# A change to a kernel

A Trainium2 kernel in raw Bass. Each change is traced through the code before it is run; then its result is given, and at the end why.

## The inputs

From the reference program:

~~~python
D_MODEL = 1024
BATCH = 1
SEQ = 256
DEPTH = 2
N_MIXERS = 2
N_ATTN_LAYERS = (DEPTH + 1) // 2
N_SGU_LAYERS = DEPTH // 2
N_HEADS = 16
N_KV_HEADS = 4
HEAD_DIM = 64
Q_PER_KV = N_HEADS // N_KV_HEADS
WINDOW = 128
BLOCK = 128
Q_DIM = N_HEADS * HEAD_DIM
KV_DIM = N_KV_HEADS * HEAD_DIM
QKV_DIM = Q_DIM + 2 * KV_DIM
ALIBI_MAX_BIAS = 8.0
CHUNK = 128
SGU_HALF = 3 * D_MODEL
N_SGU_GROUPS = 8
SGU_GROUP_DIM = SGU_HALF // N_SGU_GROUPS
D_FF = 2816
CONV_WIDTH = 3
EPS = 1e-6
DEPTH_2 = 1
D_SSM = D_MODEL
SSM_HEAD_DIM = 64
SSM_HEADS = D_SSM // SSM_HEAD_DIM
SSM_GROUPS = 2
SSM_STATE = 128
CONV_WIDTH_2 = 5
D_XBC = D_SSM + 2 * SSM_GROUPS * SSM_STATE
ATTN_HEAD_DIM = 64
ATTN_HEADS = D_MODEL // ATTN_HEAD_DIM
ATTN_KV_HEADS = 4
D_ATTN = ATTN_HEADS * ATTN_HEAD_DIM
D_KV = ATTN_KV_HEADS * ATTN_HEAD_DIM
D_MIX = D_SSM + D_ATTN
D_FF_2 = 4 * D_MODEL
IN_SIZES = (D_SSM, D_XBC, 2 * SSM_HEADS, D_ATTN, D_KV, D_KV)
D_IN = sum(IN_SIZES)
_drawn_inputs = setup_inputs
def setup_inputs(seed=0):
    out = dict(first_inputs(seed))
    for name, value in second_inputs(seed + 1).items():
        if name != "x":
            out[name + "_2"] = value
    return out
def setup_inputs(seed=0):
    import zlib
    import numpy as np
    out = dict(_drawn_inputs(seed))
    spreads = {}
    factors = {'sgu_ln_g': 3.365,
     'sgu_ln_b': 8.0,
     'ffn_conv_b': 3.192,
     'conv_b_2': 8.0,
     'd_skip_2': 5.5,
     'ssm_norm_2': 2.898,
     'attn_sink_2': 8.0,
     'norm_mlp_post_2': 3.059}
    for name, (base, spread) in spreads.items():
        noise = np.random.default_rng([zlib.crc32(name.encode()), seed]).standard_normal(out[name].shape)
        drawn = base * np.exp(spread * noise) if base else spread * noise
        out[name] = __import__('jax').numpy.asarray(drawn.astype(out[name].dtype))
    for name, factor in factors.items():
        out[name] = (out[name] * factor).astype(out[name].dtype)
    return out
~~~

## The kernel

This version passes the check below. Parts that the changes do not touch are left out, as marked.

~~~python
import math
from collections import namedtuple
import concourse.bass as bass
import numpy as np
from concourse import mybir
F32 = mybir.dt.float32
F32R = mybir.dt.float32r
ACT = mybir.ActivationFunctionType
ALU = mybir.AluOpType
AX = mybir.AxisListType
P = 128
SEQ = 256
TT = SEQ // P
D = 1024
KT = D // P
EPS = 1e-6
HEADS, KV_HEADS, DH = 16, 4, 64
# ... lines 18 to 21 left out
FT = 2816 // P
SG = 3072
SGT = SG // P
SGC = SG // 512
GROUPS = 8
XT = 1536 // P
MT = 4096 // P
RING = 6
UNIT = 1024
N_QKV1 = 0
N_WO1 = N_QKV1 + QT + KVT + 2
N_FFN0 = N_WO1 + KT
N_SGV = N_FFN0 + 3 * FT
N_SGU = N_SGV + 4 * SGC
N_SGO = N_SGU + SGT
N_FFN1 = N_SGO + SGT
N_XBC = N_FFN1 + 3 * FT
N_QKV2 = N_XBC + XT
# ... lines 40 to 47 left out
C_XBC = C_CONV + 2 * FT * 4
C_LN = C_XBC + XT * 6
COLS = C_LN + SGT * 2
M_SINK1, M_SINK2, M_BV, M_DTB, M_ALOG, M_SKIP, M_BS, MISC = np.cumsum(
    [0, HEADS, HEADS, KV_HEADS * DH, 2 * HEADS, 2 * HEADS, HEADS, GROUPS * P]).tolist()
# ... lines 53 to 59 stand in the diff
        return nc.alloc_semaphore(name)
    def signals(prefix, names):
        return namedtuple(prefix, names)(*(sem(f"{prefix}_{name}") for name in names.split()))
    raw = sb("raw", [P, RING, UNIT])
# ... lines 64 to 66 left out
    a_hi = sb("a_hi", [P, 2 * KT, SEQ], F32R)
    a_lo = sb("a_lo", [P, 2 * KT, SEQ], F32R)
    cols = sb("cols", [P, COLS])
    misc = sb("misc", [P, MISC])
    tab = sb("tab", [P, TABLES])
    row = sb("row", [P, 2, D])
    wdt = sb("wdt", [P, KT, 32])
    wdt_hi = sb("wdt_hi", [P, KT, 32], F32R)
    wdt_lo = sb("wdt_lo", [P, KT, 32], F32R)
    st = sb("st", [P, 96])
    pad = sb("pad", [P, 2, SEQ + 4])
    arena = sb("arena", [P, 16640])
    ps = nc.alloc_psum_tensor("ps", [P, 8, 512], F32)
    def cut(at, *shape):
        n = math.prod(shape)
        assert at + n <= 16640
        v = arena[:, at:at + n]
        if len(shape) == 1:
            return v
        names = "abcd"[:len(shape)]
        return v.rearrange(f"p ({' '.join(names)}) -> p {' '.join(names)}",
                           **{k: s for k, s in zip(names[1:], shape[1:])})
    ident, le, gt, ge, lt, one = (tab[:, o:o + P] for o in (T_ID, T_LE, T_GT, T_GE, T_LT, T_ONE))
    ybuf = cut(0, TT, D)
    junk = cut(2048, D)
    raw_loaded = [sem(f"raw_loaded{s}") for s in range(RING)]
# ... lines 93 to 101 stand in the diff
        if n >= RING:
            act.wait_ge(unit_used, n - RING + 1 + RING * i)
        act.activation(w_hi[:, s, :], raw[:, s, :], ACT.Copy).then_inc(hi_done, 1)
    def lo_of(dve, n, i=0):
        s = n % RING
        dve.wait_ge(hi_done, n + 1 + RING * i)
        dve.tensor_tensor(w_lo[:, s, :], raw[:, s, :], w_hi[:, s, :].bitcast(F32),
                          ALU.subtract).then_inc(lo_done, 1)
    act_at, dve_at = [0], [0]
    def hi_to(act, n):
        while act_at[0] <= min(n, UNITS - 1):
            hi_of(act, act_at[0])
            act_at[0] += 1
    def lo_to(dve, n):
        while dve_at[0] <= min(n, UNITS - 1):
            lo_of(dve, dve_at[0])
            dve_at[0] += 1
    def three(pe, o, l_hi, l_lo, r_hi, r_lo, first, last):
# ... lines 120 to 137 stand in the diff
                mm = three(pe, o[tt], a_hi[:, k0 + k, t], a_lo[:, k0 + k, t],
                           w_hi[:, s, c], w_lo[:, s, c], k0 + k == 0, k0 + k == KT - 1)
        mm.then_inc(unit_used, 1)
    def accumulate(pe, n, slot, first, last, i=0):
        s = n % RING
        pe.wait_ge(lo_done, n + 1 + RING * i)
        for tt in range(TT):
            t = slice(tt * P, (tt + 1) * P)
            for a, b, f, z in ((a_hi, w_hi, first, False), (a_hi, w_lo, False, False),
                               (a_lo, w_hi, False, last)):
                for c in range(2):
                    mm = pe.matmul(ps[:, 2 * tt + c, :], a[:, slot, t],
                                   b[:, s, c * 512:(c + 1) * 512], start=f, stop=z)
        mm.then_inc(unit_used, 1)
    pre_sems = signals("pre", "sum mean root inv scaled turned hi lo")
    post_sems = signals("post", "sum mean root inv scaled turned hi lo")
    add_sems = signals("update", "biased term added")
    Norm = namedtuple("Norm", "n sum mean root inv scaled turned hi lo")
    Update = namedtuple("Update", "n post pre biased term added")
    def turn_pe(pe, q):
        for tt in range(TT):
            pe.wait_ge(q.scaled, TT * q.n + tt + 1)
            for k in range(KT):
                o = turned(k)[:, tt * P:(tt + 1) * P]
                mm = pe.transpose(o, ybuf[:, tt, k * P:(k + 1) * P], ident)
            mm.then_inc(q.turned, 1)
    def norm_act(act, q, view, done, c0):
        for tt in range(TT):
            act.wait_ge(*done(tt))
            if tt:
                act.wait_ge(q.sum, TT * q.n + tt)
            act.activation(junk[:, :], view(tt), ACT.Square,
                           accum_out=st[:, c0 + tt:c0 + tt + 1]).then_inc(q.sum, 1)
        act.wait_ge(q.mean, q.n + 1)
        act.activation(st[:, c0 + 4:c0 + 6], st[:, c0 + 2:c0 + 4], ACT.Sqrt).then_inc(q.root, 1)
    def norm_dve(dve, q, c0, width=D):
# ... lines 174 to 180 left out
        for tt in range(TT):
# ... lines 182 to 187 left out
    def halves_act(act, q, g):
        act.wait_ge(q.turned, TT * (q.n + 1))
        for k in range(KT):
            if k >= 4:
                act.wait_ge(q.lo, KT * q.n + k - 3)
            act.activation(a_hi[:, k, :], turned(k), ACT.Copy, scale=gain(g, k)).then_inc(q.hi, 1)
    def halves_dve(dve, q, g):
        dve.wait_ge(q.turned, TT * (q.n + 1))
        for k in range(KT):
            dve.wait_ge(q.hi, KT * q.n + k + 1)
            dve.scalar_tensor_tensor(a_lo[:, k, :], turned(k), gain(g, k),
                                     a_hi[:, k, :].bitcast(F32), ALU.mult,
                                     ALU.subtract).then_inc(q.lo, 1)
    def update(n, pre):
# ... lines 202 to 235 stand in the diff
    F_CV, F_GL, F_PR = cut(3072, 2, SEQ), cut(3584, 2, SEQ), cut(4096, 2, SEQ)
    def ffn_sems(name):
        return signals(name, "copied conv gelu product hi lo")
    def f_g(n0, t):
        return n0 + 3 * t - 1 if t else n0
    def f_out(n0, t):
        return n0 + 3 * FT - 1 if t == FT - 1 else n0 + 4 + 3 * t
    def ffn_in_pe(pe, f, n0, t, i=0, first=False):
        b = t % 2
        if not first:
# ... lines 246 to 256 stand in the diff
        with pe.Fori(0, (FT - 2) // 2) as i:
            for t in (2, 3):
                ffn_in_pe(pe, f, n0, t, i)
                pe.wait_ge(f.lo, t + 2 * i)
                accumulate(pe, f_out(n0, t - 1), KT + (t - 1) % 2, False, False, i)
        pe.wait_ge(f.lo, FT)
        accumulate(pe, f_out(n0, FT - 1), KT + (FT - 1) % 2, False, True)
    def ffn_act_step(act, f, n0, t, i, split):
        b = t % 2
# ... lines 266 to 272 stand in the diff
            act.wait_ge(f.product, t - 1 + 2 * i)
        act.activation(F_GL[:, b, :], F_CV[:, b, :], ACT.Gelu_apprx_tanh).then_inc(f.gelu, 1)
        split(1)
        act.wait_ge(f.product, t + 1 + 2 * i)
        if t >= 2:
            act.wait_ge(unit_used, f_out(n0, t - 2) + 1 + RING * i)
        act.activation(a_hi[:, KT + b, :], F_PR[:, b, :], ACT.Copy).then_inc(f.hi, 1)
        split(2)
    def ffn_dve_step(dve, f, n0, layer, t, i, split):
# ... lines 282 to 288 left out
        dve.tensor_scalar(F_CV[:, b, :], pad[:, b, 0:SEQ], col(0), col(3), ALU.mult,
                          ALU.add).then_inc(f.conv, 1)
        for k in (1, 2):
            dve.wait_ge(f.conv, 3 * t + k + 6 * i)
            dve.scalar_tensor_tensor(F_CV[:, b, :], pad[:, b, k:k + SEQ], col(k), F_CV[:, b, :],
                                     ALU.mult, ALU.add).then_inc(f.conv, 1)
        split(0)
# ... lines 296 to 302 stand in the diff
        dve.tensor_tensor(a_lo[:, KT + b, :], F_PR[:, b, :], a_hi[:, KT + b, :].bitcast(F32),
                          ALU.subtract).then_inc(f.lo, 1)
    def ffn_run(eng, step, half_of, half_to, at, n0):
# ... lines 306 to 312 left out
    def ffn_act(act, f, n0):
        ffn_run(act, lambda t, i, s: ffn_act_step(act, f, n0, t, i, s), hi_of, hi_to, act_at, n0)
    def ffn_dve(dve, f, n0, layer):
# ... lines 316 to 326 stand in the diff
        for j in range(QKT):
            lo_to(dve, n0 + j + 5)
            dve.wait_ge(unit_used, n0 + j + 1)
# ... lines 330 to 336 stand in the diff
            if biased:
                dve.tensor_tensor(A_V[:, tt, :], ps[:, 2 + tt, 0:256], misc[:, M_BV:M_BV + 256],
                                  ALU.add).then_inc(v_out, 1)
            else:
                dve.tensor_copy(A_V[:, tt, :], ps[:, 2 + tt, 0:256]).then_inc(v_out, 1)
        lo_to(dve, n0 + QKT + 1 + RING)
# ... lines 343 to 352 left out
    def attn_pe(pe, q, first, busy=None):
        seen, at, width = attn_plan(first)
        def scores(g):
            half = slice(64 * (g % 2), 64 * (g % 2) + 64)
            for r in range(REP):
                if g >= 1:
                    pe.wait_ge(q.biased, REP * (g - 1) + r + 1)
                for b in range(TT):
                    keys = seen[b]
                    mm = pe.matmul(ps[:, r, at[b]:at[b] + P * len(keys)],
# ... lines 363 to 366 left out
        def turn(g, r):
# ... lines 368 to 371 left out
            for j in range(width // P):
                mm = pe.transpose(ps[:, 4 + r % 2, j * P:(j + 1) * P],
                                  A_S[:, g % 2, r, j * P:(j + 1) * P], ident)
            mm.then_inc(q.turned, 1)
        def values(g, r):
# ... lines 377 to 381 left out
            for b in range(TT):
                for j, kb in enumerate(seen[b]):
                    c = at[b] + j * P
                    o = (r % 2) * SEQ + b * P
                    mm = pe.matmul(ps[half, 6 + r // 2, o:o + P],
# ... lines 387 to 404 left out
    def attn_act(act, q, first):
        seen, at, width = attn_plan(first)
# ... lines 407 to 426 left out
    def attn_dve(dve, q, first, m_sink):
        seen, at, width = attn_plan(first)
        dist = tab[:, T_D1:T_D1 + width] if first else tab[:, T_D2:T_D2 + width]
        def maxima(g):
# ... lines 431 to 447 left out
            two = lambda k: stat(k).rearrange("p (b r) -> p b r", b=TT)
# ... lines 449 to 464 left out
        for g in range(KV_HEADS):
# ... lines 466 to 468 left out
            for r in (0, 2):
                dve.wait_ge(q.turned, REP * g + r + 1)
                dve.tensor_copy(A_PT[:, 0, 0:width], ps[:, 4, 0:width]).then_inc(q.copied_even, 1)
            dve.wait_ge(q.hi, g + 1)
            half = slice(64 * (g % 2), 64 * (g % 2) + 64)
            t = KT + REP * (g // 2)
            dve.tensor_tensor(a_lo[half, t:t + REP, :],
                              ps[half, 6:8, :].rearrange("p a (b c) -> p (a b) c", b=2),
# ... lines 477 to 502 stand in the diff
        pe.wait_ge(g_sem.masked, 1)
# ... lines 504 to 512 stand in the diff
        for p in range(3):
            for k in range(2):
                features(pe, N_SGU + 2 * p + k, ps[:, 4 + p, k * SEQ:(k + 1) * SEQ])
        with pe.Fori(0, SGT // 6 - 1) as i:
            for p in range(3, 6):
                pe.wait_ge(g_sem.u, p - 2 + 3 * i)
                for k in range(2):
                    features(pe, N_SGU + 2 * p + k, ps[:, 4 + p % 3, k * SEQ:(k + 1) * SEQ], i)
# ... lines 521 to 540 stand in the diff
                       ACT.Copy).then_inc(g_sem.rows_out, 1)
        hi_to(act, N_SGV + 5)
        for c in range(SGC):
            hi_to(act, N_SGV + 4 * c + 8)
            for tt in range(TT):
                act.wait_ge(unit_used, N_SGV + 4 * c + 4)
# ... lines 547 to 550 left out
        def moments():
            act.wait_ge(g_sem.stat, 2)
            for tt in range(TT):
# ... lines 554 to 560 stand in the diff
            act.activation(lns[:, L_ROOT:L_ROOT + 2], lns[:, L_VAR:L_VAR + 2], ACT.Sqrt).then_inc(g_sem.root, 1)
        def pair(p, i, split):
            split(0)
            act.wait_ge(unit_used, N_SGU + 2 * p + 2 + 6 * i)
            dst = G_U[:, 2 * p:2 * p + 2, :] if isinstance(i, int) else G_U[:, bass.ds(2 * p + 6 * i, 2), :]
# ... lines 566 to 570 left out
        moments()
        with act.Fori(0, SGT // 6 - 1) as i:
            for p in range(3, 6):
# ... lines 574 to 606 stand in the diff
        dve.wait_ge(g_sem.v, 2 * SGC)
        dve.tensor_reduce(lns[:, L_TOT:L_TOT + 2], lns[:, L_SUM:L_SUM + 12].rearrange("p (a b) -> p a b", a=2),
                          AX.X, ALU.add).then_inc(g_sem.stat, 1)
        dve.wait_ge(g_sem.stat, 1)
        dve.tensor_scalar(lns[:, L_NEG:L_NEG + 2], lns[:, L_TOT:L_TOT + 2], -1.0 / SG, None,
                          ALU.mult).then_inc(g_sem.stat, 1)
# ... lines 613 to 617 left out
        dve.tensor_scalar(lns[:, L_VAR:L_VAR + 2], lns[:, L_VSUM:L_VSUM + 2], 1.0 / SG, EPS,
                          ALU.mult, ALU.add).then_inc(g_sem.stat, 1)
# ... lines 620 to 622 left out
        dve.tensor_tensor(lns[:, L_SHIFT:L_SHIFT + 2], lns[:, L_INV:L_INV + 2], lns[:, L_NEG:L_NEG + 2],
                          ALU.mult).then_inc(g_sem.stat, 1)
        with dve.Fori(0, SGT // 6 - 1) as i:
# ... lines 626 to 664 stand in the diff
            pool.tensor_tensor(G_AFF[:, b, :], G_AFF[:, b, :], misc[:, M_BS + g * P:M_BS + (g + 1) * P],
                               ALU.add).then_inc(g_sem.affine, 1)
        pool.wait_ge(g_sem.rows_out, 1)
        for j in range(SGT):
            affine(j)
    S_X, S_B, S_F = cut(6144, TT, D), cut(8192, TT, 256), cut(8704, 4, SEQ)
    S_XD, S_XDD, S_ST = cut(9728, 2, 512), cut(10752, 512), cut(11264, 2, 512)
    S_E, S_LA, S_CB, S_T = cut(12288, 4, 512), cut(14336, 2, 512), cut(15360, 2, 2, P), cut(15872, 512)
    S_CV, S_SL = cut(12288, 2, SEQ), cut(12800, 2, SEQ)
    S_Z = cut(6144, TT, D)
# ... lines 675 to 682 stand in the diff
                pe.wait_ge(x_sem.moved, j - 1)
            for tt in range(TT):
                mm = pe.transpose(ps[:, 6 + j % 2, tt * P:(tt + 1) * P],
                                  xbc_dst(j)[:, tt * P:(tt + 1) * P], ident)
            mm.then_inc(x_sem.turned, 1)
# ... lines 688 to 694 stand in the diff
    def xbc_act(act):
        def move(j):
            act.wait_ge(x_sem.turned, j + 1)
            dst = S_X[:, :, j * P:(j + 1) * P] if j < 8 else S_B[:, :, (j - 8) * P:(j - 7) * P]
            act.activation(dst, ps[:, 6 + j % 2, 0:SEQ].rearrange("p (a b) -> p a b", a=TT),
                           ACT.Copy).then_inc(x_sem.moved, 1)
        for j in range(XT):
            hi_to(act, N_XBC + j + 5)
# ... lines 703 to 709 stand in the diff
            if 2 <= j < 8:
                act.wait_ge(x_sem.turned, j - 1)
            act.activation(xbc_dst(j), S_CV[:, j % 2, :], ACT.Silu).then_inc(x_sem.silu, 1)
        move(XT - 3)
    def xbc_dve(dve):
        for j in range(XT):
# ... lines 716 to 723 left out
            for k in range(1, 5):
                dve.wait_ge(x_sem.conv, 5 * j + k)
                dve.scalar_tensor_tensor(S_CV[:, b, :], pad[:, b, k:k + SEQ], cols[:, c + k:c + k + 1],
                                         S_CV[:, b, :], ALU.mult, ALU.add).then_inc(x_sem.conv, 1)
    dts = sb("dts", [P, 12, 64])
    ex = sb("ex", [P, 4, HEADS])
    ea = sb("ea", [P, 32])
    d_sem = signals("dt", "w_loaded w_hi w_lo product step exp ln a sums decay")
    V_A, V_NEG, V_E, V_U, V_L, V_D, V_EQ, V_D2, V_RD, V_T, V_DT, V_DA = range(12)
    def dt_pe(pe):
        pe.wait_ge(d_sem.w_lo, 1)
        for tt in range(TT):
            t = slice(tt * P, (tt + 1) * P)
            for k in range(KT):
                mm = three(pe, ps[:, 0, 32 * tt:32 * tt + 32], a_hi[:, k, t], a_lo[:, k, t],
                           wdt_hi[:, k, :], wdt_lo[:, k, :], k == 0, k == KT - 1)
        mm.then_inc(d_sem.product, 1)
    def dt_sums_pe(pe):
        pe.wait_ge(d_sem.step, 12)
        da = dts[:, V_DA, :].rearrange("p (a b) -> p a b", a=TT)
        for n, (m, c, d) in enumerate(((gt, 0, 0), (lt, 1, 1), (ge, 0, 1), (le, 1, 0))):
            mm = pe.matmul(ps[:, 0, 128 + 16 * n:144 + 16 * n], m, da[:, c, 16 * d:16 * d + 16],
                           start=True, stop=True)
        mm.then_inc(d_sem.sums, 1)
    def dt_act(act):
        act.wait_ge(d_sem.step, 2)
        act.activation(dts[:, V_E, :], dts[:, V_NEG, :], ACT.Exp).then_inc(d_sem.exp, 1)
        act.activation(ea[:, :], misc[:, M_ALOG:M_ALOG + 32], ACT.Exp).then_inc(d_sem.exp, 1)
        act.wait_ge(d_sem.step, 3)
        act.activation(dts[:, V_L, :], dts[:, V_U, :], ACT.Ln).then_inc(d_sem.ln, 1)
    def decay_act(act):
        act.wait_ge(d_sem.sums, 1)
        act.activation(ex[:, :, :].rearrange("p a b -> p (a b)"), ps[:, 0, 128:192], ACT.Exp).then_inc(d_sem.decay, 1)
    def dt_dve(dve):
        v = lambda k: dts[:, k, :]
        two = lambda k: v(k).rearrange("p (a b) -> p a b", a=TT)
        row32 = lambda t, o: t[:, o:o + 32].rearrange("p (a b) -> p a b", a=1).to_broadcast([P, TT, 32])
        step = [0]
        def then(ins):
            ins.then_inc(d_sem.step, 1)
            step[0] += 1
            dve.wait_ge(d_sem.step, step[0])
        dve.wait_ge(d_sem.product, 1)
        then(dve.tensor_tensor(two(V_A), ps[:, 0, 0:64].rearrange("p (a b) -> p a b", a=TT), row32(misc, M_DTB), ALU.add))
        then(dve.scalar_tensor_tensor(v(V_NEG), v(V_A), -1.0, v(V_A), ALU.mult, ALU.min))
        dve.wait_ge(d_sem.exp, 2)
        then(dve.tensor_scalar(v(V_U), v(V_E), 1.0, None, ALU.add))
        then(dve.tensor_scalar(v(V_D), v(V_U), 1.0, None, ALU.subtract))
        then(dve.tensor_scalar(v(V_EQ), v(V_U), 1.0, None, ALU.is_equal))
        then(dve.tensor_tensor(v(V_D2), v(V_D), v(V_EQ), ALU.add))
        then(dve.reciprocal(v(V_RD), v(V_D2)))
        then(dve.tensor_tensor(v(V_T), v(V_E), v(V_RD), ALU.mult))
        dve.wait_ge(d_sem.ln, 1)
# ... lines 777 to 794 left out
    def ssd_pe(pe):
        def diff(b):
# ... lines 797 to 799 left out
            for h in range(4):
                mm = pe.matmul(ps[:, 4 + b % 2, h * P:(h + 1) * P], S_LA[:, b % 2, h * P:(h + 1) * P],
# ... lines 802 to 810 left out
        def diagonal(j):
# ... lines 812 to 817 left out
            for h in range(4):
                o = (4 * q + h) * DH
                for d in range(2):
                    mm = pe.matmul(ps[:, c, o:o + DH], S_E[:, (2 * j + d) % 4, h * P:(h + 1) * P],
# ... lines 822 to 923 left out
        for tt in range(TT):
            dve.tensor_tensor(ybuf[:, tt, :], ybuf[:, tt, :], S_Z[:, tt, :], ALU.mult).then_inc(z_sem.gated, 1)
    M_PR, M_RL = cut(3072, 3, SEQ), cut(3840, 3, SEQ)
    m_sem = signals("mlp", "relu square hi lo")
    def m_up(t):
        return N_MLP + 2 * t - 1 if t else N_MLP
    def m_down(t):
        return N_MLP + 2 * MT - 1 if t == MT - 1 else N_MLP + 2 + 2 * t
    def mlp_in_pe(pe, t, i=0):
        if t >= 3:
# ... lines 934 to 941 stand in the diff
            accumulate(pe, m_down(t - 1), KT + (t - 1) % 3, t == 1, False)
        with pe.Fori(0, (MT - 5) // 3) as i:
            for t in (5, 6, 7):
                mlp_in_pe(pe, t, i)
                pe.wait_ge(m_sem.lo, t + 3 * i)
                accumulate(pe, m_down(t - 1), KT + (t - 1) % 3, False, False, i)
        pe.wait_ge(m_sem.lo, MT)
        accumulate(pe, m_down(MT - 1), KT + (MT - 1) % 3, False, True)
    def mlp_act(act):
        def step(t, i, split):
# ... lines 952 to 958 stand in the diff
                act.wait_ge(unit_used, m_down(t - 3) + 1 + RING * i)
            act.activation(a_hi[:, KT + t % 3, :], M_PR[:, t % 3, :], ACT.Copy).then_inc(m_sem.hi, 1)
            split(1)
        mlp_steps(act, step, hi_of, hi_to, act_at)
    def mlp_dve(dve):
        def step(t, i, split):
            dve.wait_ge(m_sem.relu, t + 1 + 3 * i)
# ... lines 966 to 984 left out
    first, mix = Norm(0, *pre_sems), Norm(5, *pre_sems)
    updates = [update(n, Norm(k, *pre_sems)) for n, k in enumerate((1, 2, 3, 4, 6, 7))]
    ffn = [ffn_sems("ffn0"), ffn_sems("ffn1")]
    at1, at2 = attn_sems("attn1"), attn_sems("attn2")
    x_rows = x_in.rearrange("(t p) d -> p t d", p=P)
    with nc.Block() as block:
        @block.sync
        def _(sp):
# ... lines 993 to 998 stand in the diff
                    sp.dma_start(raw[:, s, :], w[bass.ds(i * RING + RING + s, 1)].rearrange("a p n -> p (a n)")
                                 ).then_inc(raw_loaded[s], 16)
# ... lines 1001 to 1044 stand in the diff
            update_act(act, updates[0], N_FFN0 - 1, 1, True)
            act.wait_ge(pad_ready, 1)
            ffn_act(act, ffn[0], N_FFN0)
            update_act(act, updates[1], N_SGV - 1, 2, False)
# ... lines 1049 to 1063 left out
            update_act(act, updates[4], N_MLP - 1, 5, False)
            mlp_act(act)
            update_act(act, updates[5], UNITS - 1, None, False)
        @block.vector
# ... lines 1068 to 1078 stand in the diff
            ffn_dve(dve, ffn[0], N_FFN0, 0)
            update_dve(dve, updates[1], N_SGV - 1, 2, 2, None)
            sgu_dve(dve)
            update_dve(dve, updates[2], N_FFN1 - 1, 3, 3, None)
# ... lines 1083 to 1092 left out
            attn_dve(dve, at2, False, M_SINK2)
            lo_to(dve, N_MLP - 1)
            update_dve(dve, updates[4], N_MLP - 1, 5, 5, None)
            mlp_dve(dve)
# ... lines 1097 to 1106 stand in the diff
                accumulate(pe, N_WO1 + k, KT + k, k == 0, k == KT - 1)
            turn_pe(pe, updates[0].pre)
            ffn_pe(pe, ffn[0], N_FFN0, updates[0].pre)
            turn_pe(pe, updates[1].pre)
            sgu_pe(pe, updates[1].pre)
            turn_pe(pe, updates[2].pre)
            ffn_pe(pe, ffn[1], N_FFN1, updates[2].pre)
            turn_pe(pe, updates[3].pre)
# ... lines 1115 to 1121 stand in the diff
            ssd_pe(pe)
            z_pe(pe)
            turn_pe(pe, mix)
            ready(pe, mix)
            attn_pe(pe, at2, False)
            pe.wait_ge(at2.lo, KV_HEADS)
# ... lines 1128 to 1141 left out
def as_tokens(m, width):
    k, n = m.shape
    nk = UNIT // width
# ... lines 1145 to 1161 left out
    before = np.where(f > p, p + P - f, FAR)
# ... lines 1163 to 1178 left out
def layouts(v):
# ... lines 1180 to 1205 left out
    cols = np.concatenate([*(tiles(g) for g in gains), tiles(bq[:D][order]), tiles(bq[D:D + 256]), conv, xc, ln], 1)
    misc = np.concatenate([v["attn_sinks"][0], v["attn_sink_2"][0], bq[D + 256:], v["dt_bias_2"].ravel(),
# ... lines 1208 to 1211 left out
    wdt = dt.reshape(KT, P, 32).transpose(1, 0, 2)
    arrays = dict(w=w, x=v["x"][0], cols=cols, misc=misc, tables=tables(), rows=rows, ws=ws, wdt=wdt)
    return {k: np.ascontiguousarray(a) for k, a in arrays.items()}
~~~

## The check

Each version is built for the chip and then run in the instruction-level simulator with its race detector on. The run must end, and the outputs must be finite and agree with the reference within bounds. A version can fail by a data race, a semaphore race, a deadlock, NaN or inf, wrong values, a read of memory that it has not written, or a refusal by the build. The simulator fills memory that was never written with NaN and refuses most reads of bytes that still belong to an earlier tile. The race detector takes semaphore waits and drains, with what follows from them, as order. Queue order serves between TensorE's matmuls and transposes, except in the row-tile case below; on another engine it does not order a compute instruction's write after an earlier compute instruction's read, whatever the distance. It also counts as data races, when nothing orders them, two engines on one PSUM bank and 32-partition quadrant, reads included; two matmuls from different row tiles of one tiling mode into one bank and quadrant; and two Pool instructions in which different Q7 cores both read or both write the same 16 partitions, the cores being counted from each operand's start partition. A wait on an engine's compute instruction covers its earlier compute instructions. Most reads of SBUF or PSUM bytes last written under another tensor's name are refused, padding included.

## Change 1, to the kernel above

~~~diff
--- before.py
+++ after.py
@@ -53,7 +53,7 @@
 T_ID, T_LE, T_GT, T_GE, T_LT, T_ONE, T_D1, T_D2, TABLES = np.cumsum(
     [0, P, P, P, P, P, P, 3 * P, 4 * P]).tolist()
 FAR = 1e30
-def build(nc, w, x_in, cols_in, misc_in, tables_in, rows_in, ws_in, wdt_in, out):
+def build(nc, w, x_in, cols_in, misc_in, tables_in, rows_in, ws_in, wdt_in, out, debug=None):
     def sb(name, shape, dt=F32):
         return nc.alloc_sbuf_tensor(name, shape, dt)
     def sem(name):
@@ -93,9 +93,11 @@
     hi_done = sem("hi_done")
     lo_done = sem("lo_done")
     unit_used = sem("unit_used")
-    x_loaded, const_loaded, ws_loaded = sem("x_loaded"), sem("const_loaded"), sem("ws_loaded")
+    x_loaded, ident_loaded, cols_loaded = sem("x_loaded"), sem("ident_loaded"), sem("cols_loaded")
+    const_loaded, ws_loaded = sem("const_loaded"), sem("ws_loaded")
     row_loaded = [sem("row_loaded0"), sem("row_loaded1")]
     out_done, pad_ready = sem("out_done"), sem("pad_ready")
+    dumped = sem("dumped")
     def hi_of(act, n, i=0):
         s = n % RING
         act.wait_ge(raw_loaded[s], 16 * (n // RING + 1) + 16 * i)
@@ -120,18 +122,22 @@
         pe.matmul(o, l_hi, r_hi, start=first, stop=False)
         pe.matmul(o, l_hi, r_lo, start=False, stop=False)
         return pe.matmul(o, l_lo, r_hi, start=False, stop=last)
-    def features(pe, n, o, i=0):
+    def features(pe, n, o, i=0, pre=None):
         s = n % RING
         pe.wait_ge(lo_done, n + 1 + RING * i)
         for k in range(KT):
+            if pre is not None:
+                pe.wait_ge(pre.lo, KT * pre.n + k + 1)
             c = slice(k * P, (k + 1) * P)
             mm = three(pe, o, w_hi[:, s, c], w_lo[:, s, c], a_hi[:, k, :], a_lo[:, k, :],
                        k == 0, k == KT - 1)
         mm.then_inc(unit_used, 1)
-    def tokens(pe, n, o, k0, nk, width, i=0):
+    def tokens(pe, n, o, k0, nk, width, i=0, pre=None):
         s = n % RING
         pe.wait_ge(lo_done, n + 1 + RING * i)
         for k in range(nk):
+            if pre is not None:
+                pe.wait_ge(pre.lo, KT * pre.n + k0 + k + 1)
             c = slice(k * width, (k + 1) * width)
             for tt in range(TT):
                 t = slice(tt * P, (tt + 1) * P)
@@ -202,34 +208,44 @@
         return Update(n, Norm(n, *post_sems), pre, *add_sems)
     acc = [ps[:, 2 * tt:2 * tt + 2, :].rearrange("p a b -> p (a b)") for tt in range(TT)]
     def update_act(act, u, n_last, g, bias):
+        hi_to(act, n_last + RING - 1)
         if bias:
             norm_act(act, u.post, lambda tt: ybuf[:, tt, :], lambda tt: (u.biased, tt + 1), 0)
         else:
-            norm_act(act, u.post, lambda tt: acc[tt], lambda tt: (unit_used, n_last + 1), 0)
-        hi_to(act, n_last + RING)
+            norm_act(act, u.post, lambda tt: acc[tt],
+                     lambda tt: (u.term, TT * u.n + 1) if tt else (unit_used, n_last + 1), 0)
         if g is None:
             return
         norm_act(act, u.pre, lambda tt: x[:, tt, :], lambda tt: (u.added, TT * u.n + tt + 1), 8)
         halves_act(act, u.pre, g)
     def update_dve(dve, u, n_last, g, r, bias):
+        lo_to(dve, n_last + RING - 1)
+        dve.wait_ge(row_loaded[r % 2], 16 * (r // 2 + 1))
+        dve.wait_ge(unit_used, n_last + 1)
         if bias is not None:
-            dve.wait_ge(unit_used, n_last + 1)
             dve.wait_ge(row_loaded[bias % 2], 16 * (bias // 2 + 1))
             for tt in range(TT):
                 dve.tensor_tensor(ybuf[:, tt, :], acc[tt], row[:, bias % 2, :],
                                   ALU.add).then_inc(u.biased, 1)
+            for tt in range(TT):
+                dve.wait_ge(u.post.sum, TT * u.n + tt + 1)
+                dve.tensor_tensor(ybuf[:, tt, :], ybuf[:, tt, :], row[:, r % 2, :],
+                                  ALU.mult).then_inc(u.term, 1)
+        else:
+            for n, tt in enumerate((1, 0)):
+                if n:
+                    dve.wait_ge(u.post.sum, TT * u.n + 1)
+                dve.tensor_tensor(ybuf[:, tt, :], acc[tt], row[:, r % 2, :], ALU.mult).then_inc(u.term, 1)
         norm_dve(dve, u.post, 0)
-        dve.wait_ge(row_loaded[r % 2], 16 * (r // 2 + 1))
+        dve.wait_ge(u.term, TT * (u.n + 1))
         for tt in range(TT):
-            dve.scalar_tensor_tensor(ybuf[:, tt, :], ybuf[:, tt, :] if bias is not None else acc[tt],
-                                     st[:, 6 + tt:7 + tt], row[:, r % 2, :], ALU.mult,
-                                     ALU.mult).then_inc(u.term, 1)
-            dve.wait_ge(u.term, TT * u.n + tt + 1)
-            dve.tensor_tensor(x[:, tt, :], x[:, tt, :], ybuf[:, tt, :], ALU.add).then_inc(u.added, 1)
+            if debug is not None and u.n:
+                dve.wait_ge(dumped, 16 * u.n)
+            dve.scalar_tensor_tensor(x[:, tt, :], ybuf[:, tt, :], st[:, 6 + tt:7 + tt], x[:, tt, :],
+                                     ALU.mult, ALU.add).then_inc(u.added, 1)
         dve.wait_ge(u.added, TT * (u.n + 1))
         if g is None:
             return
-        lo_to(dve, n_last + RING)
         norm_dve(dve, u.pre, 8)
         scale_dve(dve, u.pre, 8, x)
         halves_dve(dve, u.pre, g)
@@ -246,11 +262,13 @@
             pe.wait_ge(f.product, t - 1 + 2 * i)
         features(pe, f_g(n0, t), ps[:, 4 + b, 0:SEQ], i)
         features(pe, f_g(n0, t) + 1, ps[:, 6 + b, 0:SEQ], i)
+    def f_banks(t, i):
+        return (0, 1) if t == 0 and isinstance(i, int) else (4 + t % 2, 6 + t % 2)
     def ready(pe, q):
         pe.wait_ge(q.lo, KT * (q.n + 1))
     def ffn_pe(pe, f, n0, pre):
-        ready(pe, pre)
-        ffn_in_pe(pe, f, n0, 0, first=True)
+        for n in range(2):
+            features(pe, n0 + n, ps[:, n, 0:SEQ], pre=pre)
         ffn_in_pe(pe, f, n0, 1, first=True)
         pe.wait_ge(f.lo, 1)
         accumulate(pe, f_out(n0, 0), KT, True, False)
@@ -266,7 +284,7 @@
         act.wait_ge(unit_used, f_g(n0, t) + 1 + RING * i)
         if t >= 2:
             act.wait_ge(f.conv, 3 * t - 3 + 6 * i)
-        act.activation(pad[:, b, 2:2 + SEQ], ps[:, 4 + b, 0:SEQ], ACT.Copy).then_inc(f.copied, 1)
+        act.activation(pad[:, b, 2:2 + SEQ], ps[:, f_banks(t, i)[0], 0:SEQ], ACT.Copy).then_inc(f.copied, 1)
         split(0)
         act.wait_ge(f.conv, 3 * t + 3 + 6 * i)
         if t >= 2:
@@ -296,7 +314,7 @@
         split(1)
         dve.wait_ge(f.gelu, t + 1 + 2 * i)
         dve.wait_ge(unit_used, f_g(n0, t) + 2 + RING * i)
-        dve.tensor_tensor(F_PR[:, b, :], F_GL[:, b, :], ps[:, 6 + b, 0:SEQ],
+        dve.tensor_tensor(F_PR[:, b, :], F_GL[:, b, :], ps[:, f_banks(t, i)[1], 0:SEQ],
                           ALU.mult).then_inc(f.product, 1)
         split(2)
         dve.wait_ge(f.hi, t + 1 + 2 * i)
@@ -316,11 +334,13 @@
         ffn_run(dve, lambda t, i, s: ffn_dve_step(dve, f, n0, layer, t, i, s), lo_of, lo_to, dve_at, n0)
     A_Q, A_K, A_V = cut(3072, QT, SEQ), cut(5120, KVT, SEQ), cut(5632, TT, KV_HEADS * DH)
     QKT = QT + KVT
-    def qkv_pe(pe, n0, qk_out, v_out):
+    def qk_bank(j):
+        return 4 + j % 4 if j else 0
+    def qkv_pe(pe, n0, qk_out, pre=None):
         for j in range(QKT):
             if j >= 4:
                 pe.wait_ge(qk_out, j - 3)
-            features(pe, n0 + j, ps[:, 4 + j % 4, 0:SEQ])
+            features(pe, n0 + j, ps[:, qk_bank(j), 0:SEQ], pre=pre if j == 0 else None)
         for h in range(2):
             tokens(pe, n0 + QKT + h, [ps[:, 2, 0:256], ps[:, 3, 0:256]], 4 * h, 4, 256)
     def qkv_dve(dve, n0, qk_out, v_out, biased):
@@ -330,7 +350,7 @@
             dst = A_Q[:, j, :] if j < QT else A_K[:, j - QT, :]
             scale = DH ** -0.5 if j < QT else 1.0
             bias = cols[:, C_BQK + j:C_BQK + j + 1] if biased else 0.0
-            dve.tensor_scalar(dst, ps[:, 4 + j % 4, 0:SEQ], bias, scale, ALU.add,
+            dve.tensor_scalar(dst, ps[:, qk_bank(j), 0:SEQ], bias, scale, ALU.add,
                               ALU.mult).then_inc(qk_out, 1)
         dve.wait_ge(unit_used, n0 + QKT + 2)
         for tt in range(TT):
@@ -477,26 +497,26 @@
                               a_hi[half, t:t + REP, :].bitcast(F32), ALU.subtract).then_inc(q.lo, 1)
     G_V, G_U = cut(0, TT, SG), cut(TT * SG, SGT, SEQ)
     G_WS, G_R = cut(12288, GROUPS, P), cut(13312, GROUPS, P)
-    G_VN, G_AFF, G_SV, G_PR = cut(14336, 2, TT, P), cut(14848, 2, P), cut(15104, 2, SEQ), cut(15616, 2, SEQ)
+    G_VN, G_AFF, G_PR = cut(14336, 3, TT, P), cut(15104, 3, P), cut(15488, 3, SEQ)
     lns = sb("lns", [P, 40])
     L_SUM, L_SQ, L_TOT, L_NEG, L_VSUM, L_VAR, L_ROOT, L_INV, L_SHIFT = 0, 12, 24, 26, 28, 30, 32, 34, 36
     g_sem = signals("sgu", "v u masked rows rows_out stat square root vn mixed affine gated product hi lo")
-    VB = (4, 6, 2)
-    def sgu_v_pe(pe, c, first=False):
+    VB = (2, 4, 6)
+    def sgu_v_pe(pe, c, first=False, pre=None):
         if not first:
             pe.wait_ge(g_sem.v, 2 * (c - 2))
         b = VB[c % 3]
         for k in range(4):
-            tokens(pe, N_SGV + 4 * c + k, [ps[:, b, :], ps[:, b + 1, :]], 2 * k, 2, 512)
+            tokens(pe, N_SGV + 4 * c + k, [ps[:, b, :], ps[:, b + 1, :]], 2 * k, 2, 512, pre=pre)
     def sgu_spatial(pe, j, i=0):
         pe.wait_ge(g_sem.vn, 2 * j + 2 + 12 * i)
-        if j >= 2:
-            pe.wait_ge(g_sem.gated, j - 1 + 6 * i)
+        if j >= 3:
+            pe.wait_ge(g_sem.gated, j - 2 + 6 * i)
         for c in range(TT):
             g = j // 3
             rhs = G_WS[:, g, :] if isinstance(i, int) else \
                 G_WS[:, bass.ds(g + 2 * i, 1), :].rearrange("p a t -> p (a t)")
-            mm = pe.matmul(ps[:, 4 + j % 2, c * P:(c + 1) * P], G_VN[:, j % 2, c, :], rhs,
+            mm = pe.matmul(ps[:, 4 + j % 3, c * P:(c + 1) * P], G_VN[:, j % 3, c, :], rhs,
                            start=True, stop=True)
         mm.then_inc(g_sem.mixed, 1)
     def sgu_pe(pe, pre):
@@ -504,9 +524,8 @@
         for h in range(2):
             mm = pe.matmul(ps[:, h, :], one, G_WS[:, 4 * h:4 * h + 4, :], start=True, stop=True)
         mm.then_inc(g_sem.rows, 1)
-        ready(pe, pre)
         for c in range(3):
-            sgu_v_pe(pe, c, first=True)
+            sgu_v_pe(pe, c, first=True, pre=None if c else pre)
         for c in range(3, 6):
             sgu_v_pe(pe, c)
         pe.wait_ge(g_sem.v, 2 * SGC)
@@ -521,20 +540,18 @@
         pe.wait_ge(g_sem.u, SGT // 2)
         def out_tile(j, i=0):
             pe.wait_ge(g_sem.lo, j + 1 + 6 * i)
-            accumulate(pe, N_SGO + j, KT + j % 2, j == 0, j == SGT - 1, i)
-        sgu_spatial(pe, 0)
-        sgu_spatial(pe, 1)
+            accumulate(pe, N_SGO + j, KT + j % 3, j == 0, j == SGT - 1, i)
+        for j in range(3):
+            sgu_spatial(pe, j)
         out_tile(0)
         with pe.Fori(0, 3) as i:
             for j in range(1, 7):
-                sgu_spatial_loop(pe, j + 1, i)
+                sgu_spatial(pe, j + 2, i)
                 out_tile(j, i)
         for j in range(19, SGT):
-            if j + 1 < SGT:
-                sgu_spatial(pe, j + 1)
+            if j + 2 < SGT:
+                sgu_spatial(pe, j + 2)
             out_tile(j)
-    def sgu_spatial_loop(pe, j, i):
-        sgu_spatial(pe, j, i)
     def sgu_act(act):
         act.wait_ge(g_sem.rows, 1)
         act.activation(G_R.rearrange("p a b -> p (a b)"), ps[:, 0:2, :].rearrange("p a b -> p (a b)"),
@@ -554,7 +571,7 @@
                 for c in range(SGC):
                     if tt or c:
                         act.wait_ge(g_sem.square, SGC * tt + c)
-                    act.activation(G_PR.rearrange("p a b -> p (a b)"), G_V[:, tt, c * 512:(c + 1) * 512],
+                    act.activation(G_PR[:, 0:2, :].rearrange("p a b -> p (a b)"), G_V[:, tt, c * 512:(c + 1) * 512],
                                    ACT.Square, bias=lns[:, L_NEG + tt:L_NEG + tt + 1],
                                    accum_out=lns[:, L_SQ + 6 * tt + c:L_SQ + 6 * tt + c + 1]).then_inc(g_sem.square, 1)
             act.wait_ge(g_sem.stat, 4)
@@ -574,33 +591,36 @@
                 pair(p, i, lambda j, p=p: hi_of(act, N_SGU + 2 * p + 6 + j, i))
         act_at[0] = N_SGO + 6
         def vn(j, i=0):
-            if j >= 2:
-                act.wait_ge(g_sem.mixed, j - 1 + 6 * i)
+            if j >= 3:
+                act.wait_ge(g_sem.mixed, j - 2 + 6 * i)
             for tt in range(TT):
                 src = G_V[:, tt, j * P:(j + 1) * P] if isinstance(i, int) else \
                     G_V[:, tt, bass.ds(j * P + 6 * P * i, P)]
-                act.activation(G_VN[:, j % 2, tt, :], src, ACT.Identity,
+                act.activation(G_VN[:, j % 3, tt, :], src, ACT.Identity,
                                bias=lns[:, L_SHIFT + tt:L_SHIFT + tt + 1],
                                scale=lns[:, L_INV + tt:L_INV + tt + 1]).then_inc(g_sem.vn, 1)
         def high(j, i=0):
             act.wait_ge(g_sem.product, j + 1 + 6 * i)
-            if j >= 2:
-                act.wait_ge(unit_used, N_SGO + j - 1 + 6 * i)
-            act.activation(a_hi[:, KT + j % 2, :], G_PR[:, j % 2, :], ACT.Copy).then_inc(g_sem.hi, 1)
+            if j >= 3:
+                act.wait_ge(unit_used, N_SGO + j - 2 + 6 * i)
+            act.activation(a_hi[:, KT + j % 3, :], G_PR[:, j % 3, :], ACT.Copy).then_inc(g_sem.hi, 1)
         act.wait_ge(g_sem.stat, 6)
-        vn(0)
-        vn(1)
-        high(0)
+        for j in range(4):
+            if j == 3:
+                high(0)
+            vn(j)
+        high(1)
         with act.Fori(0, 3) as i:
             for j in range(1, 7):
-                vn(j + 1, i)
-                high(j, i)
+                vn(j + 3, i)
+                high(j + 1, i)
                 hi_of(act, N_SGO + j + 5, i)
         act_at[0] = N_SGO + 24
         for j in range(19, SGT):
+            if j + 3 < SGT:
+                vn(j + 3)
             if j + 1 < SGT:
-                vn(j + 1)
-            high(j)
+                high(j + 1)
             hi_to(act, N_SGO + j + 5)
     def sgu_dve(dve):
         lo_to(dve, N_SGV + 4 * SGC - 1 + 6)
@@ -626,39 +646,48 @@
             for n in range(12, 18):
                 lo_of(dve, N_SGU + n, i)
         dve_at[0] = N_SGO + 6
-        def gate(j, i, split):
-            b = j % 2
+        def gate(j, i=0):
+            b = j % 3
             c = C_LN + 2 * j
             g = cols[:, c:c + 1] if isinstance(i, int) else cols[:, bass.ds(c + 12 * i, 1)]
             u = G_U[:, j, :] if isinstance(i, int) else \
                 G_U[:, bass.ds(j + 6 * i, 1), :].rearrange("p a t -> p (a t)")
             dve.wait_ge(g_sem.mixed, j + 1 + 6 * i)
             dve.wait_ge(g_sem.affine, 2 * j + 2 + 12 * i)
-            dve.scalar_tensor_tensor(G_SV[:, b, :].rearrange("p (c t) -> p c t", c=TT),
+            if j >= 3:
+                dve.wait_ge(g_sem.lo, j - 2 + 6 * i)
+            dve.scalar_tensor_tensor(G_PR[:, b, :].rearrange("p (c t) -> p c t", c=TT),
                                      ps[:, 4 + b, 0:SEQ].rearrange("p (c t) -> p c t", c=TT), g,
                                      G_AFF[:, b:b + 1, :].to_broadcast([P, TT, P]), ALU.mult,
                                      ALU.add).then_inc(g_sem.gated, 1)
             dve.wait_ge(g_sem.gated, j + 1 + 6 * i)
-            dve.tensor_tensor(G_PR[:, b, :], G_SV[:, b, :], u, ALU.mult).then_inc(g_sem.product, 1)
-            split()
+            dve.tensor_tensor(G_PR[:, b, :], G_PR[:, b, :], u, ALU.mult).then_inc(g_sem.product, 1)
+        def low(j, i=0):
             dve.wait_ge(g_sem.hi, j + 1 + 6 * i)
-            dve.tensor_tensor(a_lo[:, KT + b, :], G_PR[:, b, :], a_hi[:, KT + b, :].bitcast(F32),
-                              ALU.subtract).then_inc(g_sem.lo, 1)
-        gate(0, 0, lambda: None)
+            dve.tensor_tensor(a_lo[:, KT + j % 3, :], G_PR[:, j % 3, :],
+                              a_hi[:, KT + j % 3, :].bitcast(F32), ALU.subtract).then_inc(g_sem.lo, 1)
+        gate(0)
+        gate(1)
+        low(0)
+        gate(2)
+        low(1)
         with dve.Fori(0, 3) as i:
             for j in range(1, 7):
-                gate(j, i, lambda: lo_of(dve, N_SGO + j + 5, i) if j > 1 else None)
-                if j == 1:
-                    lo_of(dve, N_SGO + 6, i)
+                gate(j + 2, i)
+                lo_of(dve, N_SGO + j + 5, i)
+                low(j + 1, i)
         dve_at[0] = N_SGO + 24
         for j in range(19, SGT):
-            gate(j, 0, lambda: None)
+            if j + 2 < SGT:
+                gate(j + 2)
             lo_to(dve, N_SGO + j + 5)
+            if j + 1 < SGT:
+                low(j + 1)
     def sgu_pool(pool):
         def affine(j):
-            b, c, g = j % 2, C_LN + 2 * j + 1, j // 3
-            if j >= 2:
-                pool.wait_ge(g_sem.gated, j - 1)
+            b, c, g = j % 3, C_LN + 2 * j + 1, j // 3
+            if j >= 3:
+                pool.wait_ge(g_sem.gated, j - 2)
             pool.tensor_tensor(G_AFF[:, b, :], G_R[:, g, :], cols[:, c:c + 1].to_broadcast([P, P]),
                                ALU.mult).then_inc(g_sem.affine, 1)
             pool.wait_ge(g_sem.affine, 2 * j + 1)
@@ -675,8 +704,9 @@
     x_sem = signals("xbc", "copied conv silu turned moved")
     def xbc_dst(j):
         return S_SL[:, j % 2, :] if j < 8 else S_F[:, j - 8, :]
+    def x_bank(j):
+        return 4 + j % 2 if j else 0
     def xbc_pe(pe, pre):
-        ready(pe, pre)
         def turn(j):
             pe.wait_ge(x_sem.silu, j + 1)
             if j >= 2:
@@ -688,7 +718,7 @@
         for j in range(XT):
             if j >= 2:
                 pe.wait_ge(x_sem.copied, j - 1)
-            features(pe, N_XBC + j, ps[:, 4 + j % 2, 0:SEQ])
+            features(pe, N_XBC + j, ps[:, x_bank(j), 0:SEQ], pre=None if j else pre)
             if j >= 2:
                 turn(j - 2)
         pe.wait_ge(x_sem.copied, XT)
@@ -703,7 +733,7 @@
             act.wait_ge(unit_used, N_XBC + j + 1)
             if j >= 2:
                 act.wait_ge(x_sem.conv, 5 * (j - 1))
-            act.activation(pad[:, j % 2, 2:2 + SEQ], ps[:, 4 + j % 2, 0:SEQ], ACT.Copy).then_inc(x_sem.copied, 1)
+            act.activation(pad[:, j % 2, 2:2 + SEQ], ps[:, x_bank(j), 0:SEQ], ACT.Copy).then_inc(x_sem.copied, 1)
             if j >= 3:
                 move(j - 3)
             act.wait_ge(x_sem.conv, 5 * j + 5)
@@ -934,8 +964,7 @@
             pe.wait_ge(m_sem.relu, t - 2 + 3 * i)
         features(pe, m_up(t), ps[:, 4 + t % 3, 0:SEQ], i)
     def mlp_pe(pe, pre):
-        ready(pe, pre)
-        mlp_in_pe(pe, 0)
+        features(pe, m_up(0), ps[:, 0, 0:SEQ], pre=pre)
         for t in (1, 2, 3, 4):
             mlp_in_pe(pe, t)
             pe.wait_ge(m_sem.lo, t)
@@ -952,7 +981,7 @@
             act.wait_ge(unit_used, m_up(t) + 1 + RING * i)
             if t >= 3:
                 act.wait_ge(m_sem.square, t - 2 + 3 * i)
-            act.activation(M_RL[:, t % 3, :], ps[:, 4 + t % 3, 0:SEQ], ACT.Relu).then_inc(m_sem.relu, 1)
+            act.activation(M_RL[:, t % 3, :], ps[:, 4 + t % 3 if t else 0, 0:SEQ], ACT.Relu).then_inc(m_sem.relu, 1)
             split(0)
             act.wait_ge(m_sem.square, t + 1 + 3 * i)
             if t >= 3:
@@ -993,6 +1022,10 @@
             sp.dma_start(x[:], x_rows).then_inc(x_loaded, 16)
             for s in range(RING):
                 sp.dma_start(raw[:, s, :], w[s]).then_inc(raw_loaded[s], 16)
+                if s == 2:
+                    sp.dma_start(misc[:], misc_in.to_broadcast([P, MISC])).then_inc(const_loaded, 16)
+            sp.dma_start(tab[:, P:], tables_in[:, P:]).then_inc(const_loaded, 16)
+            sp.dma_start(wdt[:], wdt_in).then_inc(const_loaded, 16)
             with sp.Fori(0, UNITS // RING - 1) as i:
                 for s in range(RING):
                     sp.wait_ge(lo_done, s + 1 + RING * i)
@@ -1001,44 +1034,48 @@
             sp.wait_ge(add_sems.added, 6 * TT)
             sp.dma_start(out.rearrange("(t p) d -> p t d", p=P), x[:]).then_inc(out_done, 16)
             sp.wait_ge(out_done, 16)
+            if debug is not None:
+                sp.wait_ge(dumped, 16 * 5)
         @block.gpsimd
         def _(pool):
             def load_row(r):
                 pool.dma_start(row[:, r % 2, :], rows_in[r:r + 1, :].to_broadcast([P, D])).then_inc(row_loaded[r % 2], 16)
-            def updated(u):
+            def dump(u):
                 pool.wait_ge(add_sems.added, TT * (u + 1))
+                if debug is not None:
+                    pool.dma_start(debug[u].rearrange("(t p) d -> p t d", p=P), x[:]).then_inc(dumped, 16)
             pool.memset(pad[:], 0.0).then_inc(pad_ready, 1)
             load_row(0)
             load_row(1)
+            pool.wait_ge(const_loaded, 48)
+            pool.dma_start(G_WS, ws_in).then_inc(ws_loaded, 16)
             pool.wait_ge(ws_loaded, 16)
-            pool.wait_ge(const_loaded, 64)
             pool.tensor_tensor(G_WS, G_WS, le.rearrange("p (a b) -> p a b", a=1).to_broadcast([P, GROUPS, P]),
                                ALU.mult).then_inc(g_sem.masked, 1)
             pool.wait_ge(updates[0].biased, TT)
             load_row(2)
-            updated(0)
+            dump(0)
             load_row(3)
-            updated(1)
+            dump(1)
             load_row(4)
             sgu_pool(pool)
-            updated(2)
+            dump(2)
             load_row(5)
-            updated(3)
+            dump(3)
             load_row(6)
             ssd_pool(pool)
-            updated(4)
+            dump(4)
         @block.scalar
         def _(act):
-            act.dma_start(cols[:], cols_in).then_inc(const_loaded, 16)
-            act.dma_start(tab[:], tables_in).then_inc(const_loaded, 16)
-            act.dma_start(misc[:], misc_in.to_broadcast([P, MISC])).then_inc(const_loaded, 16)
-            act.dma_start(wdt[:], wdt_in).then_inc(const_loaded, 16)
-            act.dma_start(G_WS, ws_in).then_inc(ws_loaded, 16)
+            act.dma_start(ident, tables_in[:, T_ID:T_ID + P]).then_inc(ident_loaded, 16)
+            act.dma_start(cols[:], cols_in).then_inc(cols_loaded, 16)
             norm_act(act, first, lambda tt: x[:, tt, :], lambda tt: (x_loaded, 16), 8)
+            hi_to(act, 1)
+            act.wait_ge(cols_loaded, 16)
+            halves_act(act, first, 0)
             hi_to(act, 5)
-            act.wait_ge(const_loaded, 64)
+            act.wait_ge(const_loaded, 48)
             act.activation(wdt_hi[:], wdt[:], ACT.Copy).then_inc(d_sem.w_hi, 1)
-            halves_act(act, first, 0)
             hi_to(act, N_WO1 + RING - 1)
             attn_act(act, at1, True)
             hi_to(act, N_FFN0 - 1)
@@ -1068,11 +1105,13 @@
         def _(dve):
             norm_dve(dve, first, 8)
             scale_dve(dve, first, 8, x)
-            lo_to(dve, 5)
+            lo_to(dve, 1)
+            dve.wait_ge(cols_loaded, 16)
+            halves_dve(dve, first, 0)
+            dve.wait_ge(const_loaded, 48)
+            qkv_dve(dve, N_QKV1, at1.qk, at1.v, True)
             dve.wait_ge(d_sem.w_hi, 1)
             dve.tensor_tensor(wdt_lo[:], wdt[:], wdt_hi[:].bitcast(F32), ALU.subtract).then_inc(d_sem.w_lo, 1)
-            halves_dve(dve, first, 0)
-            qkv_dve(dve, N_QKV1, at1.qk, at1.v, True)
             attn_dve(dve, at1, True, M_SINK1)
             lo_to(dve, N_FFN0 - 1)
             update_dve(dve, updates[0], N_FFN0 - 1, 1, 1, 0)
@@ -1097,10 +1136,9 @@
             update_dve(dve, updates[5], UNITS - 1, None, 6, None)
         @block.tensor
         def _(pe):
-            pe.wait_ge(const_loaded, 64)
+            pe.wait_ge(ident_loaded, 16)
             turn_pe(pe, first)
-            ready(pe, first)
-            qkv_pe(pe, N_QKV1, at1.qk, at1.v)
+            qkv_pe(pe, N_QKV1, at1.qk, first)
             attn_pe(pe, at1, True)
             pe.wait_ge(at1.lo, KV_HEADS)
             for k in range(KT):
@@ -1115,7 +1153,7 @@
             xbc_pe(pe, updates[3].pre)
             dt_pe(pe)
             pe.wait_ge(x_sem.moved, XT - 2)
-            qkv_pe(pe, N_QKV2, at2.qk, at2.v)
+            qkv_pe(pe, N_QKV2, at2.qk)
             dt_sums_pe(pe)
             pe.wait_ge(at2.qk, QKT)
             pe.wait_ge(at2.v, TT)
~~~

### Trace

1. Hunks in diff order.
- `build` gains `debug=None`. `const_loaded` is split into `ident_loaded`, `cols_loaded` and `const_loaded`; `dumped` is added.
- `features` and `tokens` take `pre` and wait on `pre.lo` per k.
- `update_act`/`update_dve`: look-ahead moved earlier and cut to `n_last + RING - 1`; row multiply moved before the norm, counted in `u.term`; fused add into `x`.
- FFN t = 0 moves to banks 0 and 1 (`f_banks`).
- QKV j = 0 moves to bank 0 (`qk_bank`), in both layers.
- SGU: `VB = (2, 4, 6)`, three-slot `G_VN`, `G_AFF`, `G_PR`, no `G_SV`; spatial banks 4 to 6; deeper skew.
- XBC j = 0 and MLP t = 0 move to bank 0.
- Queues: loads move to SP and Pool; `wdt` halves and `halves` are reordered; PE waits only on `ident_loaded`.

2. Constant loads. SP issues misc, `tab[:, P:]` and wdt, 16 each, so 48 is the full count, matching every `const_loaded, 48`. PE's first tab use is `ident`, covered by `ident_loaded, 16`. Its next printed use is `one`, after `pe.wait_ge(g_sem.masked, 1)`, and Pool waited for 48 before that. Does Pool's `affine` read `cols` without a wait? It follows `g_sem.rows_out`, which Act increments after `cols_loaded, 16`. Closed.

3. Startup order. DVE: `lo_to(dve, 1)`, halves, then `qkv_dve`, whose j = 0 asks lo up to unit 5 (hi_done 6). Act supplies it with `hi_to(act, 5)` after its halves. The closing `lo_to(n0 + QKT + 1 + RING)` asks for no more than `hi_to(act, N_WO1 + RING - 1)`: N_WO1 is QKT + 2, so both end at QKT + 7. Act's `wdt_hi` in between waits only on DMA. No cycle.

4. `update`. `hi_to(n_last + 5)` waits unit_used ≥ n_last, so the last unit is not needed; the old bound needed n_last + 1. No deadlock. The missing unit is caught up by later `hi_to` calls where printed (SGV, XBC); FFN's and MLP's prologues are left out.
Without bias, DVE reads `acc[1]` (banks 2, 3) while Act squares `acc[0]` (banks 0, 1). Act's tt = 1 waits `u.term` ≥ 2n + 1, DVE's tt = 0 waits `post.sum` ≥ 2n + 1, so the banks swap in order. With bias, the in-place multiply waits `post.sum`, after Act has read that half. The `x` write waits `u.term` 2(n + 1). `dumped` is skipped with debug None. Closed.

5. SGU. Space: G_VN 14336 to 15104, G_AFF to 15488, G_PR to 16256, under 16640.
DVE runs gate 0, gate 1, low 0, gate 2, low 1; in the loop, gate(3) waits lo 1 (low 0 done), then low(2). Act runs vn 0 to 2, high 0, vn(3) waiting mixed 1, high 1; in the loop vn(4) waits mixed 2, high(2) waits product 3. PE runs spatial 0 to 2, out 0, spatial(3) waiting vn 8 and gated 1.
A middle trip, j = 4, i = 1 (tile 10): gate 12 waits lo 10, which low(9) of tile 9 gives. high(11) waits unit_used N_SGO + 9, given by out_tile(8). The loop's last trip is tile 18; the tails run 19 to 23 with guards at 24. Slots j%3 and 6i agree. No cycle and no overwritten slot.

6. Early features against PSUM readers. FFN t = 0 writes banks 0 and 1 while halves still read the turned tiles. The old `acc` readers precede `u.added`, hence the awaited `pre.lo`. The accumulate that reuses banks 0 and 1 waits `f.lo, 1`, after `f.product` and `f.copied` for t = 0. MLP t = 0 is the same through `m_sem.lo, 1`. XBC j = 0 in bank 0 is read by Act into pad; `pe.wait_ge(x_sem.copied, XT)` precedes `dt_pe`. SGU chunk 0 uses banks 2 and 3, and its tokens have waited for all eight lo before chunk 1 reaches bank 4. These close.

7. QKV j = 0 in bank 0, first layer: nothing has used bank 0 yet, and j = 4 waits `qk_out` 1 before going on. Closed for layer 1.

8. QKV j = 0, second layer. PE order is
`xbc_pe(pe, updates[3].pre)`, `dt_pe(pe)`, `pe.wait_ge(x_sem.moved, XT - 2)`, `qkv_pe(pe, N_QKV2, at2.qk)`.
`dt_pe` writes `ps[:, 0, 32 * tt:32 * tt + 32]`, that is bank 0, columns 0 to 63, and increments `d_sem.product`. DVE then does `dve.wait_ge(d_sem.product, 1)` and reads `ps[:, 0, 0:64]`. `qkv_pe` at j = 0 now writes `ps[:, qk_bank(0), 0:SEQ]`, bank 0, columns 0 to 255, all 128 partitions. Before the change it wrote bank 4. Does anything make the DVE read finish first?

9. Waits between the two PE writes, one by one. `x_sem.moved, XT - 2` counts Act's `move`s; `move` waits `x_sem.turned` and needs nothing from dt. The `qk_out` wait starts at `j >= 4`. `pre` is None here, so no lo wait on a norm. No `d_sem.step` wait appears before `dt_sums_pe`, which stands after `qkv_pe`. Only `pe.wait_ge(lo_done, n + 1)` for unit N_QKV2 remains, an increment from DVE.

10. Could that `lo_done` come after the dt read? DVE's printed look-ahead in `qkv_dve` is `lo_to(dve, n0 + j + 5)`, and Act's in `xbc_act` is `hi_to(act, N_XBC + j + 5)`, so hi of N_QKV2 = N_XBC + 12 is made at j = 7. DVE's counterpart in `xbc_dve` and the DVE call order are in omitted lines. If it keeps the same five-unit lead, lo of N_QKV2 is complete during the XBC loop, well before `d_sem.product`. Then the wait is already met and orders nothing after the dt read. Only a DVE stream that postpones this unit until after the first dt step would close it, and a lead that stops short of the next section would go against the ring's pattern.

11. Consequence. PE increments product and goes straight on into three matmuls per k on bank 0, while DVE has only just been released to read the same bank and quadrants. This is a TensorE write against a VectorE read on one bank × quadrant; the Trainium skill's PSUM page says the hardware neither arbitrates nor stalls this, and colliding reads get wrong data. Even without an exact overlap, the dt product may be overwritten by query values. The detector sees an unordered write and read of the same columns.

12. Remaining places. `dt_sums_pe` writes bank 0, columns 128 to 191, after all of QKV; j = 4 waited `qk_out` 1, so the j = 0 read of bank 0 is over. The V tokens stay in banks 2 and 3.

13. Weighing. Startup, update, SGU and the other bank moves close on printed waits. The bank 0 clash between the dt product and the second QKV's first tile has no printed order, apart from a `lo_done` wait expected to be met long before. The forecast is a data race there; wrong dt values would be its later effect.

Verdict before the run: it fails with a data race (chance of passing: 8 in 100).

### Result

The version failed with a data race.

~~~text
PsumBankConflict: PSUM bank conflict (core 0): DVE READ(ps) and the earlier PE WRITE(ps) both use PSUM bank 0, partitions 0-31, and nothing orders them: the earlier instruction is PE instruction #4808 and engine DVE is only synchronized with PE instructions through #4790.
Prior Instruction I-6240 :  PE Matmult out=[dt.float32@ps_set:[[4096, 128], [1, 256]]] in=[dt.float32r@a_hi_set+1280:[[4096, 128], [1, 256]], dt.float32r@w_lo_set+2688:[[6144, 128], [1, 128]]] start_tensor_calc=False stop_tensor_calc=False tile_size=(128, 128) tile_position=(0, 0) 
Current Instruction I-3023 : DVE TensorTensor wait:S[dt_product]>=1 out=[dt.float32@dts_set:[[768, 128], [1, 64]]] in=[dt.float32@ps_set:[[4096, 128], [1, 64]], dt.float32@misc_set+288:[[1392, 128], [0, 2], [1, 32]]] op=AluOpType.add  update:S[dt_step]++1
~~~

## Trying a fix

Step 8 found this. The `DVE TensorTensor` waiting `S[dt_product]>=1` reads bank 0. PE #4808 writes 256 columns there from `a_hi_set+1280`, k = 5; DVE knows PE only through #4790. Layer 2 needs its old bank 4, chosen identically by writer and reader through `n0`.

~~~diff
--- before.py
+++ after.py
@@ -335,11 +335,11 @@
     A_Q, A_K, A_V = cut(3072, QT, SEQ), cut(5120, KVT, SEQ), cut(5632, TT, KV_HEADS * DH)
     QKT = QT + KVT
-    def qk_bank(j):
-        return 4 + j % 4 if j else 0
+    def qk_bank(n0, j):
+        return 0 if j == 0 and n0 == N_QKV1 else 4 + j % 4
     def qkv_pe(pe, n0, qk_out, pre=None):
         for j in range(QKT):
             if j >= 4:
                 pe.wait_ge(qk_out, j - 3)
-            features(pe, n0 + j, ps[:, qk_bank(j), 0:SEQ], pre=pre if j == 0 else None)
+            features(pe, n0 + j, ps[:, qk_bank(n0, j), 0:SEQ], pre=pre if j == 0 else None)
         for h in range(2):
             tokens(pe, n0 + QKT + h, [ps[:, 2, 0:256], ps[:, 3, 0:256]], 4 * h, 4, 256)
@@ -351,5 +351,5 @@
             scale = DH ** -0.5 if j < QT else 1.0
             bias = cols[:, C_BQK + j:C_BQK + j + 1] if biased else 0.0
-            dve.tensor_scalar(dst, ps[:, qk_bank(j), 0:SEQ], bias, scale, ALU.add,
+            dve.tensor_scalar(dst, ps[:, qk_bank(n0, j), 0:SEQ], bias, scale, ALU.add,
                               ALU.mult).then_inc(qk_out, 1)
         dve.wait_ge(unit_used, n0 + QKT + 2)
~~~

Layer 2's first query tile returns to bank 4, whose last XBC reader is covered by `x_sem.copied, XT`, so no QKV write meets the dt read. Layer 1 keeps bank 0 and its early start. No count or space changes. The other bank 0 moves have printed waits, and `high(2, i)`, which skips its `unit_used` wait, is ordered through `product` and `mixed`. A fault in the left-out prologues or the shortened look-ahead remains the main risk. Chance of passing: 84 in 100.

The patched version passed the check.

The pass confirms that layer 2's first query tile in bank 4 no longer meets the dt read; the patched version was not run on a chip. The patch cures the fault by separating banks, without a new wait. It gives up bank 0 for that tile only, where `pre` is None and no per-k wait existed. The rest of the change passed with it, though no run tested its hunks alone. The DVE side of the patch rests on a left-out line: the second `qkv_dve` call is not printed, and it must pass `N_QKV2` as `n0` for reader and writer to choose the same bank.

## Why change 1 failed

Two engines may not use one PSUM bank and quadrant unordered. The check states this as a data race, and the Trainium skill's PSUM page says the hardware does not arbitrate. Before the change, tile 0 went to bank 4, clear of the dt product. The results on a chip could be wrong too: besides a possible collision, the query matmuls may overwrite columns 0 to 63 before DVE has read them.

The trace in hindsight. The forecast was right, by the real cause. Steps 8 and 9 decided it: they go through the waits between the two PE writes and find none tied to the dt read.

Step 2 is false in "Its next printed use is `one`": after the first `turn_pe`, PE uses `ident` again in `attn_pe` and in `turn_pe(pe, updates[0].pre)`, before `one`. `ident_loaded` covers these, so nothing follows from it.

Step 10 rested on the left-out DVE order and on an assumed look-ahead; the message settles that `lo_done` gave no protection. Step 7's "nothing has used bank 0 yet" is unproven, since the banks of `turned(k)` are not printed; the patched version keeps that placement in layer 1 and passed. Step 6, and the try where it says that the other bank 0 moves "have printed waits", lean on the same unprinted banks, since the first matmuls wait for only part of the halves.

To carry over. When a tile is moved to another PSUM bank, list, at each call of the helper that writes it, the last use of that bank and quadrant by each other engine, and the wait, direct or through a chain of waits, that places this use before the TensorE write.
